# A change to a kernel

A Trainium2 kernel in Tile for eight cores. Each change is traced through the code before it is run; then its result is given, and at the end why.

## The inputs

From the reference program:

~~~python
D_MODEL = 1024
BATCH = 1
SEQ = 1024
DEPTH = 1
DN_HEADS = 8
DN_HEAD_DIM = 128
DN_WIDTH = DN_HEADS * DN_HEAD_DIM
CONV_K = 4
CHUNK = 64
S5_WIDTH = D_MODEL // 2
S5_GROUP = 16
S5_GROUPS = S5_WIDTH // S5_GROUP
S5_STATE = 64
EPS = 1e-6
IN_COLS = 4 * DN_WIDTH + 2 * DN_HEADS + 2 * S5_WIDTH + 2 * D_MODEL
kernel_name = 'hybrid_deltanet_s5_adaln_block'
_drawn_inputs = setup_float32
def setup_float32(seed: int = 0) -> dict:
    key = jax.random.key(0)
    ks = jax.random.split(key, 24)
    nrm = jax.random.normal
    L_, D_ = DEPTH, D_MODEL
    dt_dn = jnp.exp(jax.random.uniform(ks[4], (L_, DN_HEADS), minval=np.log(1e-3), maxval=np.log(1e-1)))
    lam_re = -0.5 + 0.01 * nrm(ks[8], (L_, S5_GROUPS, S5_STATE))
    lam_im = jnp.broadcast_to(np.pi * jnp.arange(S5_STATE, dtype=jnp.float32), (L_, S5_GROUPS, S5_STATE))
    return {
        'x': nrm(ks[0], (BATCH, SEQ, D_)),
        'c': nrm(ks[1], (BATCH, D_)),
        'w_ada': nrm(ks[2], (L_, D_, 3 * D_)) * (0.5 * D_ ** -0.5),
        'b_ada': 0.01 * nrm(ks[3], (L_, 3 * D_)),
        'w_in': nrm(ks[5], (L_, D_, IN_COLS)) * D_ ** -0.5,
        'dn_conv_w': nrm(ks[6], (L_, CONV_K, 3 * DN_WIDTH)) * CONV_K ** -0.5,
        'dn_a_log': jnp.log(jax.random.uniform(ks[7], (L_, DN_HEADS), minval=1.0, maxval=16.0)),
        'dn_dt_bias': dt_dn + jnp.log(-jnp.expm1(-dt_dn)),
        'dn_norm_w': 1.0 + 0.02 * nrm(ks[9], (L_, DN_HEAD_DIM)),
        'w_proj_a': nrm(ks[10], (L_, DN_WIDTH, D_)) * DN_WIDTH ** -0.5,
        's5_lambda_re': lam_re,
        's5_lambda_im': lam_im,
        's5_log_dt': jax.random.uniform(ks[11], (L_, S5_GROUPS), minval=np.log(1e-3), maxval=np.log(1e-1)),
        's5_b_re': nrm(ks[12], (L_, S5_GROUPS, S5_STATE, S5_GROUP)) * (2 * S5_GROUP) ** -0.5,
        's5_b_im': nrm(ks[13], (L_, S5_GROUPS, S5_STATE, S5_GROUP)) * (2 * S5_GROUP) ** -0.5,
        's5_c_re': nrm(ks[14], (L_, S5_GROUPS, S5_GROUP, S5_STATE)) * S5_STATE ** -0.5,
        's5_c_im': nrm(ks[15], (L_, S5_GROUPS, S5_GROUP, S5_STATE)) * S5_STATE ** -0.5,
        's5_d': nrm(ks[16], (L_, S5_WIDTH)),
        's5_glu_w': nrm(ks[17], (L_, S5_WIDTH, S5_WIDTH)) * S5_WIDTH ** -0.5,
        's5_glu_b': 0.01 * nrm(ks[18], (L_, S5_WIDTH)),
        'w_proj_b': nrm(ks[19], (L_, S5_WIDTH, D_)) * S5_WIDTH ** -0.5,
        'w_out': nrm(ks[20], (L_, D_, D_)) * D_ ** -0.5,
        'final_norm_w': 1.0 + 0.02 * nrm(ks[21], (D_,)),
    }
def setup_float32(seed=0):
    import zlib
    import numpy as np
    out = dict(_drawn_inputs(seed))
    spreads = {}
    factors = {'b_ada': 8.0,
     'dn_norm_w': 22.071,
     's5_lambda_re': 64.0,
     's5_lambda_im': 43.816,
     's5_log_dt': 54.088,
     's5_b_re': 54.088,
     's5_b_im': 62.424,
     's5_c_re': 54.032,
     's5_c_im': 60.472,
     's5_glu_b': 64.0,
     'final_norm_w': 7.864,
     's5_glu_w': 3.725}
    for name, (base, spread) in spreads.items():
        noise = np.random.default_rng([zlib.crc32(name.encode()), seed]).standard_normal(out[name].shape)
        drawn = base * np.exp(spread * noise) if base else spread * noise
        out[name] = __import__('jax').numpy.asarray(drawn.astype(out[name].dtype))
    for name, factor in factors.items():
        out[name] = (out[name] * factor).astype(out[name].dtype)
    return out
def setup_inputs():
    return {k: jnp.asarray(v).astype(jnp.bfloat16) for k, v in setup_float32(0).items()}
~~~

## The kernel

This version passes the check below. Parts that the changes do not touch are left out, as marked.

~~~python
import math
import numpy as np
import concourse.bass as bass
import concourse.tile as tile
from concourse import mybir
from concourse.libnrt import PhysicalAddress, get_dma_mask_from_physical, logical_to_physical_core_id
BF = mybir.dt.bfloat16
F32 = mybir.dt.float32
ALU = mybir.AluOpType
AF = mybir.ActivationFunctionType
# ... lines 11 to 17 stand in the diff
]
NWARM = 13
ENGINES = {mybir.EngineType.PE, mybir.EngineType.Activation, mybir.EngineType.DVE, mybir.EngineType.Pool}
ALL = ("core_a", "core_b", "hbm")
def input_shard_spec():
    return {
        "w_ada": (None, None, ALL),
        "b_ada": (None, ALL),
        "dn_a_log": (None, ALL),
        "dn_dt_bias": (None, ALL),
        "s5_lambda_re": (None, ALL, None),
        "s5_lambda_im": (None, ALL, None),
        "s5_log_dt": (None, ALL),
        "s5_b_re": (None, ALL, None, None),
        "s5_b_im": (None, ALL, None, None),
        "s5_c_re": (None, ALL, None, None),
        "s5_c_im": (None, ALL, None, None),
        "s5_d": (None, ALL),
    }
def _np_bf(a):
    import ml_dtypes
    return np.ascontiguousarray(a).astype(ml_dtypes.bfloat16)
def _consts():
    i = np.arange(128)
    ident = np.eye(128, dtype=np.float32)
    triu = (i[:, None] <= i[None, :]).astype(np.float32)
    masks = []
    for b in (1, 2, 4, 8, 16, 32, 64):
        j, c = i[:, None], i[None, :]
        blk = (j // (2 * b) == c // (2 * b)) & (j % (2 * b) < b) & (c % (2 * b) >= b)
        masks.append(ident - blk.astype(np.float32))
# ... lines 49 to 63 left out
def kernel(tc: tile.TileContext, ins: dict, outs: list) -> None:
# ... lines 65 to 72 left out
    V, S, G, T, SY = nc.vector, nc.scalar, nc.gpsimd, nc.tensor, nc.sync
    from contextlib import ExitStack
    with ExitStack() as es:
        sb_ = es.enter_context(tc.tile_pool(name="sb", bufs=1))
# ... lines 77 to 81 left out
            def tile(self, sh, dt, name):
                return sb_.tile(sh, dt, name=name, tag=share.get(name, name))
        sb = _Pool()
# ... lines 85 to 89 left out
        def ps(dt=F32, n=512):
            return pb.tile([128, n], dt, name="ps", tag="ps")
        def psa(dt=F32, n=512):
            return pa.tile([128, n], dt, name="psa", tag="psa")
        def psz(sh, dt=F32):
            return pz.tile(sh, dt, name="psz", tag="psz")
# ... lines 96 to 103 left out
        S.dma_start(out=cT[:], in_=ins["c"][0].rearrange("(p k) -> p k", p=128))
        wada = sb.tile([128, 8, 384], BF, name="wada")
        SY.dma_start(out=wada[:], in_=ins["w_ada"][0].rearrange("(p k) n -> p k n", p=128))
        bada = sb.tile([128, 3], BF, name="bada")
        S.dma_start(out=bada[:], in_=ins["b_ada"][0].rearrange("(j p) -> p j", p=128), allow_slow_non_contiguous=True)
        ca = sb.tile([128, 512], BF, name="ca")
        S.dma_start(out=ca[:], in_=ca_d[:, :])
        identb = ca[:, 0:128]
        S.preload_act_table_set("natural_log_exp_and_others")
        xt = sb.tile([128, 8, 1024], BF, name="xt")
        xv = ins["x"][0].rearrange("(a p) c -> p a c", p=128)
        for a in range(0, 8, 2):
            SY.dma_start(out=xt[:, a : a + 2, :], in_=xv[:, a : a + 2, :])
# ... lines 117 to 135 left out
        G.dma_start(out=LP[:, 0:64], in_=ins["s5_lambda_re"][0])
        G.dma_start(out=LP[:, 64:128], in_=ins["s5_lambda_im"][0])
        G.dma_start(out=LP[:, 144:145], in_=ins["s5_log_dt"][0].unsqueeze(1))
        G.dma_start(out=LP[:, 128:144], in_=ins["s5_d"][0].rearrange("(g i) -> g i", g=4))
        adb = sb.tile([128, 2], BF, name="adb")
        G.dma_start(out=adb[:, 0:1], in_=ins["dn_a_log"][0].partition_broadcast(128))
        G.dma_start(out=adb[:, 1:2], in_=ins["dn_dt_bias"][0].partition_broadcast(128))
# ... lines 143 to 164 left out
        G.memset(epsc[:], EPS)
        hpi = sb.tile([128, 1], F32, name="hpi")
        G.memset(hpi[:], 0.5 * math.pi)
        nhalf = s8("nhalf")
        G.memset(nhalf[:], -0.5)
# ... lines 170 to 179 left out
        psm = psz([128, 4])
        for j in range(3):
            for k in range(8):
                T.matmul(psm[:, j : j + 1], lhsT=wada[:, k, j * 128 : j * 128 + 128], rhs=cT[:, k : k + 1], start=k == 0, stop=k == 7)
        mymod = sb.tile([128, 3], F32, name="mymod")
        TT(out=mymod[:], in0=psm[:, 0:3], in1=bada[:], op=ALU.add)
        (recv,) = ccm.sems
        inc = ccm.remote_dma_broadcast_einops(mod[:], mymod[:], remote_sem=recv, repeat="R p f -> S p R f")
        ccm.wait_inc(recv, inc, acquire=[mod[:]])
# ... lines 189 to 191 left out
        warm = psz([128, 384])
        for i in range(NWARM):
            T.matmul(warm[:], lhsT=wada[:, 0, 0:128], rhs=wada[:, 1, :], start=True, stop=True)
        ss, rs = s8("ss"), s8("rs")
        dg = sb.tile([128, 8, 128], BF, name="dg")
        hT = sb.tile([128, 8, 1024], BF, name="hT")
        tp = {}
        def stat(a):
            junk = sb.tile([128, 1024], BF, name="junk%d" % (a % 2))
            if a % 2 == 0:
                S.activation(out=junk[:], in_=xt[:, a, :], func=AF.Square, accum_out=ss[:, a : a + 1])
            else:
                V.scalar_tensor_tensor(out=junk[:], in0=xt[:, a, :], scalar=1.0, in1=xt[:, a, :], op0=ALU.mult, op1=ALU.mult, accum_out=ss[:, a : a + 1])
        def rsd(hf, part):
            a4 = slice(hf * 4, hf * 4 + 4)
            if part:
                for b in range(hf * 4, hf * 4 + 4):
                    V.tensor_scalar(out=dg[:, b, :], in0=identb, scalar1=rs[:, b : b + 1], scalar2=None, op0=ALU.mult)
                return
            S.activation(out=rs[:, a4], in_=ss[:, a4], func=AF.Ln, scale=1.0 / 1024, bias=epsc[:])
            S.activation(out=rs[:, a4], in_=rs[:, a4], func=AF.Exp, scale=-0.5)
        def xtr(hf, k):
            p = tp[hf, k] = psa() if hf or k % 6 < 4 else ps()
            for a4 in range(4):
                a = hf * 4 + a4
                T.matmul(p[:, a4 * 128 : a4 * 128 + 128], lhsT=xt[:, a, k * 128 : k * 128 + 128], rhs=dg[:, a, :], start=True, stop=True)
        def xev(hf, k):
            o = hT[:, k, hf * 512 : hf * 512 + 512]
            p = tp.pop((hf, k))
            if k % 2 == 0:
                S.activation(out=o, in_=p[:], func=AF.Identity, scale=sc1[:, k : k + 1], bias=modf[:, k : k + 1])
            else:
                V.tensor_scalar(out=o, in0=p[:], scalar1=sc1[:, k : k + 1], scalar2=modf[:, k : k + 1], op0=ALU.mult, op1=ALU.add)
# ... lines 225 to 237 left out
        plp = psz([128, 4, 4])
        i4 = identb[0:4, 0:4]
        LX = sb.tile([4, 384], BF, name="LX")
        G.tensor_copy(out=LX[:, 0:256].rearrange("p (a e f) -> p a e f", a=2, e=2), in_=LP[:, 0:128].rearrange("p (a f) -> p a f", a=2).unsqueeze(2).to_broadcast([4, 2, 2, 64]))
        G.tensor_copy(out=LX[:, 256:384].rearrange("p (e f) -> p e f", e=8), in_=LP[:, 128:144].unsqueeze(1).to_broadcast([4, 8, 16]))
# ... lines 243 to 246 left out
        S.copy(out=pls[:], in_=plp[:])
        li, dcol = pls[:, 1, :], pls[:, 2, :]
        lr, dt_, lrdt, phi, phi8, hph = (st(n) for n in ("lr", "dt_", "lrdt", "phi", "phi8", "hph"))
        G.tensor_scalar(out=lr[:], in0=pls[:, 0, :], scalar1=-1e-4, scalar2=None, op0=ALU.min)
        S.activation(out=dt_[:], in_=pls[:, 3, :], func=AF.Exp)
        G.tensor_tensor(out=phi[:], in0=li, in1=dt_[:], op=ALU.mult)
        G.tensor_tensor(out=lrdt[:], in0=lr[:], in1=dt_[:], op=ALU.mult)
        G.tensor_scalar(out=phi[:], in0=phi[:], scalar1=1.0 / TWO_PI, scalar2=None, op0=ALU.mult)
        lp = st("lp", (128, 4, 16))
        G.tensor_tensor(out=lp[:], in0=lrdt[:].unsqueeze(2).to_broadcast([128, 4, 16]), in1=pw.unsqueeze(1).to_broadcast([128, 4, 16]), op=ALU.mult)
        def frac(dst, src, sh):
            r_ = sb.tile([128] + sh, F32, name="fr%d" % int(np.prod(sh)))
            G.tensor_scalar(out=r_[:], in0=src, scalar1=MAG, scalar2=-MAG, op0=ALU.add, op1=ALU.add)
            G.tensor_tensor(out=dst, in0=src, in1=r_[:], op=ALU.subtract)
        frac(phi[:], phi[:], [4])
        G.tensor_scalar(out=phi8[:], in0=phi[:], scalar1=8.0, scalar2=None, op0=ALU.mult)
        frac(phi8[:], phi8[:], [4])
        G.tensor_scalar(out=hph[:], in0=phi[:], scalar1=0.5, scalar2=None, op0=ALU.mult)
        ang = st("ang", (128, 4, 144))
        G.tensor_tensor(out=ang[:, :, 0:16], in0=phi[:].unsqueeze(2).to_broadcast([128, 4, 16]), in1=pw.unsqueeze(1).to_broadcast([128, 4, 16]), op=ALU.mult)
        G.tensor_tensor(out=ang[:, :, 16:144], in0=phi8[:].unsqueeze(2).to_broadcast([128, 4, 128]), in1=iota1.unsqueeze(1).to_broadcast([128, 4, 128]), op=ALU.mult)
        frac(ang[:], ang[:], [4, 144])
        V.tensor_scalar(out=sc1[:], in0=modf[:, 8:16], scalar1=1.0, scalar2=None, op0=ALU.add)
        xev(0, 0)
        xev(0, 1)
        rsd(1, 1)
        xtr(0, 6)
        xtr(0, 7)
        for k in range(2, 4):
            xev(0, k)
            xtr(1, k - 2)
        for k in range(4, 8):
            xev(0, k)
            if k >= 6:
                xtr(1, k - 4)
        for k in range(4):
            xev(1, k)
            xtr(1, k + 4)
        pu = [ps(), None]
        pk_ = [None, None]
        def pj(p, w, hf, m=128, mid=None):
            for k in range(8):
                T.matmul(p[0:m, :], lhsT=w[:, k, 0:m], rhs=hT[:, k, hf * 512 : hf * 512 + 512], start=k == 0, stop=k == 7)
                if k == 3 and mid:
                    mid()
        pj(pu[0], wub, 0, 80)
        for k in range(4, 8):
# ... lines 294 to 303 stand in the diff
        G.memset(cz[:, :, :, 0:1], 0.0)
        bas = sb.tile([80, 1024], F32, name="bas")
        uT = sb.tile([64, 8, 128], BF, name="uT")
        u_d = dr.tile([8, 16, 4, 128], BF, name="u_d")
        U = sb.tile([128, 4, 128], BF, name="U")
        def uev(hf, p):
            V.tensor_copy(out=bas[64:80, hf * 512 : hf * 512 + 512], in_=p[64:80, :])
            S.copy(out=uT[:, :, hf * 64 : hf * 64 + 64].rearrange("p s b -> p b s"), in_=p[0:64, :].rearrange("p (b s) -> p b s", s=8))
        B12 = st("B12", (128, 2, 4, 16))
        Ca = sb.tile([64, 2, 128], BF, name="Ca")
        C12 = sb.tile([128, 2, 4, 16], BF, name="C12")
        fab = st("fab", (128, 4, 144))
        V.tensor_copy(out=Ca[:, 0, 0:64], in_=Cn[:, 0, :])
        V.tensor_scalar(out=Ca[:, 0, 64:128], in0=Cn[:, 1, :], scalar1=-1.0, scalar2=None, op0=ALU.mult)
        V.tensor_scalar(out=Ca[:, 1, 0:64], in0=Cn[:, 1, :], scalar1=-1.0, scalar2=None, op0=ALU.mult)
        V.tensor_scalar(out=Ca[:, 1, 64:128], in0=Cn[:, 0, :], scalar1=-1.0, scalar2=None, op0=ALU.mult)
        triub = sb.tile([128, 128], BF, name="triub")
        V.tensor_copy(out=triub[:], in_=triuf)
        uev(0, pu[0])
        pcw = psz([128, 12], BF)
        T.transpose(pcw[:], cw12[:], identb[0:12, 0:12])
        cwf = sb.tile([128, 12], F32, name="cwf")
        V.tensor_copy(out=cwf[:], in_=pcw[:])
        pB = psz([128, 2, 64])
        selT, selB, selN = ca[0:64, 128:256], ca[0:64, 192:320], ca[0:64, 320:448]
        Bre, Bim = Bs[:, 0].rearrange("p g i -> p (g i)"), Bs[:, 1].rearrange("p g i -> p (g i)")
        T.matmul(pB[:, 0, :], lhsT=selT, rhs=Bre, start=True, stop=False)
        T.matmul(pB[:, 0, :], lhsT=selB, rhs=Bim, start=False, stop=True)
        T.matmul(pB[:, 1, :], lhsT=selN, rhs=Bim, start=True, stop=False)
        T.matmul(pB[:, 1, :], lhsT=selB, rhs=Bre, start=False, stop=True)
        order = {"q": 0, "k": 1, "v": 2}
        cdg = sb.tile([128, 3, 4, 128], BF, name="cdg")
        def mkdiag(eng, b):
            for j in range(4):
                eng.tensor_scalar(out=cdg[:, b, j, :], in0=identb, scalar1=cwf[:, 3 * j + b : 3 * j + b + 1], scalar2=None, op0=ALU.mult)
        mkdiag(V, 1)
        S.copy(out=B12[:].rearrange("p a g i -> p a (g i)"), in_=pB[:])
        V.scalar_tensor_tensor(out=fab[:], in0=ang[:], scalar=-1.0, in1=ang[:], op0=ALU.mult, op1=ALU.max)
        pu[1] = ps()
# ... lines 343 to 345 left out
        def zinit(L):
            for g in range(2):
                G.tensor_copy(out=Zl[L][g][:], in_=identb.unsqueeze(1).to_broadcast([128, 4, 128]))
# ... lines 349 to 354 left out
        G.tensor_copy(out=hown[:], in_=hT[:, :, bass.ds(pid * 128, 128)])
        dgg = sb.tile([128, 8, 128], BF, name="dgg")
        for k in range(8):
            G.tensor_scalar(out=dgg[:, k, :], in0=identb, scalar1=modf[:, 16 + k : 17 + k], scalar2=0.5, op0=ALU.mult, op1=ALU.mult)
        wgb = sb.tile([128, 8, 1024], BF, name="wgb")
        for k in range(0, 8, 4):
            SY.dma_start(out=wgb[:, k : k + 4, :], in_=winv[:, k : k + 4, 6160:7184])
        wzb = sb.tile([128, 8, 512], BF, name="wzb")
        SY.dma_start(out=wzb[:], in_=winv[:, :, 4624:5136])
        glw = sb.tile([128, 4, 512], BF, name="glw")
        SY.dma_start(out=glw[:], in_=ins["s5_glu_w"][0].rearrange("(k p) c -> p k c", p=128))
        wpb = sb.tile([128, 4, 1024], BF, name="wpb")
        SY.dma_start(out=wpb[:], in_=ins["w_proj_b"][0].rearrange("(k p) c -> p k c", p=128))
        xo = sb.tile([128, 1024], BF, name="xo")
        SY.dma_start(out=xo[:], in_=ins["x"][0, bass.ds(pid * 128, 128), :])
        fnw = sb.tile([128, 1024], BF, name="fnw")
        SY.dma_start(out=fnw[:], in_=ins["final_norm_w"][:].partition_broadcast(128))
# ... lines 372 to 378 left out
        def hproj(w, hf, cell):
            cell.append(ps())
            for k in range(8):
                T.matmul(cell[0][:], lhsT=w[:, k, :], rhs=hT[:, k, hf * 512 : hf * 512 + 512], start=k == 0, stop=k == 7)
                if k == 3:
                    yield 1
        def gen_pre(nm):
            for hf in range(2):
                c_ = []
                yield from hproj(win[nm], hf, c_)
                yield 2
                S.copy(out=pre[nm][:, 3 + hf * 512 : 515 + hf * 512], in_=c_[0][:])
                yield 0
        def gen_conv(nm):
            for hf in range(2):
                p = conv(nm, hf, ps)
                yield 2
                silu(nm, hf, p)
                yield 0
# ... lines 398 to 405 left out
        def gen_kt():
            pk = psz([128, 1024], BF)
            for c in range(8):
                T.transpose(pk[:, c * 128 : c * 128 + 128], kr[:, c * 128 : c * 128 + 128], identb)
            yield
            for c in range(4):
                S.activation(out=KA[0][:, c, 0:128], in_=pk[:, c * 128 : c * 128 + 128], func=AF.Identity, scale=kds[:, c : c + 1])
            yield
            for c in range(4, 8):
                S.activation(out=KA[1][:, c - 4, 0:128], in_=pk[:, c * 128 : c * 128 + 128], func=AF.Identity, scale=kds[:, c : c + 1])
            yield
            for c in range(8):
                S.activation(out=Kb[:, c, :], in_=pk[:, c * 128 : c * 128 + 128], func=AF.Identity, scale=kbs[:, c : c + 1])
                if c == 3:
                    yield
        def gen_dt():
            for g in range(2):
                p = psz([128, 512])
                for c4 in range(4):
                    T.matmul(p[:, c4 * 128 : c4 * 128 + 128], lhsT=DD[:, g * 4 + c4, :], rhs=identb, start=True, stop=False)
                    T.matmul(p[:, c4 * 128 : c4 * 128 + 128], lhsT=identb, rhs=identb, start=False, stop=True)
                yield
                S.copy(out=DT[:, g * 4 : g * 4 + 4, :].rearrange("p c d -> p (c d)"), in_=p[:])
        def gen_kq():
            for g in range(2):
                p = psz([128, 512])
# ... lines 432 to 434 left out
                yield
                TT(out=KA[g][:, :, 128:256], in0=r3(p), in1=DT[:, g * 4 : g * 4 + 4, :], op=ALU.mult)
        def gen_qn():
            S.activation(out=sqq[:], in_=qr[:], func=AF.Square)
            TT(out=qd[:], in0=qr[:], in1=EB[:], op=ALU.mult)
            yield
        def gen_qn2():
            psq = psz([128, 8])
            for c in range(8):
                T.matmul(psq[:, c : c + 1], lhsT=sqq[:, c * 128 : c * 128 + 128], rhs=ones[:, 0:1], start=True, stop=True)
            V.tensor_scalar(out=eq[:], in0=psq[:], scalar1=EPS, scalar2=128.0 * EPS, op0=ALU.add, op1=ALU.mult)
            yield
        def gen_vt():
            pv = psz([128, 1024], BF)
            for c in range(8):
                T.transpose(pv[:, c * 128 : c * 128 + 128], act["v"][:, c * 128 : c * 128 + 128], identb)
            yield
            for c in range(4):
                S.activation(out=Vb[:, c, :], in_=pv[:, c * 128 : c * 128 + 128], func=AF.Identity, scale=rk[:, c : c + 1])
            TT(out=Vb[:, 4:8, :], in0=pv[:, 512:1024].rearrange("p (c d) -> p c d", c=4), in1=rk[:, 4:8].unsqueeze(2).to_broadcast([128, 4, 128]), op=ALU.mult)
        def gen_z():
            for hf in range(2):
                c_ = []
                yield from hproj(win["z"], hf, c_)
                yield 2
                S.activation(out=zs[:, hf * 512 : hf * 512 + 512], in_=c_[0][:], func=AF.Silu)
                yield 0
# ... lines 462 to 464 left out
        def gen_gate(n):
            p = ps()
            for m in range(4):
                for k in range(8):
                    w_ = wga[n][:, k, m * 128 : m * 128 + 128] if n < 2 else wgb[:, k, n % 2 * 512 + m * 128 : n % 2 * 512 + m * 128 + 128]
                    T.matmul(p[:, m * 128 : m * 128 + 128], lhsT=w_, rhs=hown[:, k, :], start=k == 0, stop=k == 7)
                if m % 2:
                    yield 2 if m == 3 else 1
            S.activation(out=tg[:, n * 512 : n * 512 + 512], in_=p[:], func=AF.Tanh, scale=0.5)
        def gen_zb():
            p = ps()
            for m in range(4):
                for k in range(8):
                    T.matmul(p[:, m * 128 : m * 128 + 128], lhsT=wzb[:, k, m * 128 : m * 128 + 128], rhs=hown[:, k, :], start=k == 0, stop=k == 7)
                if m % 2:
                    yield 2 if m == 3 else 1
            S.activation(out=zb[:].rearrange("p m t -> p (m t)"), in_=p[:], func=AF.Silu)
        def gen_gB():
            for hf in range(2):
                p = ps()
                for r in range(4):
                    T.matmul(p[:, r * 128 : r * 128 + 128], lhsT=ones[:], rhs=dgg[:, hf * 4 + r, :], start=True, stop=True)
                if hf:
                    yield 2
                S.copy(out=gB[:, hf * 512 : hf * 512 + 512], in_=p[:])
        wts = {}
        def gen_wo():
            wts["wo"] = [sb.tile([128, 8, 512], BF, name="wo%d" % i) for i in range(2)]
            for i in range(2):
                SY.dma_start(out=wts["wo"][i][:], in_=ins["w_out"][0].rearrange("(k p) c -> p k c", p=128)[:, :, 512 * i : 512 * i + 512])
            return
            yield
        def gen_wpa():
            wts["wpa"] = sb.tile([128, 8, 1024], BF, name="wpa")
            for k in range(0, 8, 4):
                SY.dma_start(out=wts["wpa"][:, k : k + 4, :], in_=ins["w_proj_a"][0].rearrange("(k p) c -> p k c", p=128)[:, k : k + 4, :])
            return
            yield
# ... lines 503 to 512 left out
        def F(n=1):
# ... lines 514 to 525 left out
        pba = psz([128, 8, 16])
# ... lines 527 to 529 left out
        pk_[0] = ps()
        pj(pk_[0], win["k"], 0, 128, mid)
        pk_[1] = ps()
# ... lines 533 to 537 left out
        V.tensor_copy(out=dtf[:], in_=adb[:, 1:2])
        av, ax, g_ = s8("av"), s8("ax"), s8("g_")
        V.tensor_scalar(out=av[:], in0=ba[:, 1, :], scalar1=dtf[:, 0:1], scalar2=None, op0=ALU.add)
        V.scalar_tensor_tensor(out=ax[:], in0=av[:], scalar=-1.0, in1=av[:], op0=ALU.mult, op1=ALU.max)
        nea = sb.tile([128, 1], F32, name="nea")
        S.activation(out=nea[:], in_=adb[:, 0:1], func=AF.Exp)
        S.activation(out=ax[:], in_=ax[:], func=AF.Exp, scale=-1.0)
        S.activation(out=ax[:], in_=ax[:], func=AF.Ln, bias=1.0)
        V.scalar_tensor_tensor(out=g_[:], in0=av[:], scalar=0.0, in1=ax[:], op0=ALU.max, op1=ALU.add)
        V.tensor_scalar(out=g_[:], in0=g_[:], scalar1=nea[:, 0:1], scalar2=-1.0, op0=ALU.mult, op1=ALU.mult)
        ghl = sb.tile([128, 2, 8], BF, name="ghl")
        V.tensor_copy(out=ghl[:, 0, :], in_=g_[:])
        TT(out=ghl[:, 1, :], in0=g_[:], in1=ghl[:, 0, :], op=ALU.subtract)
        S.copy(out=pre["k"][:, 3:515], in_=pk_[0][:])
        S.copy(out=pre["k"][:, 515:1027], in_=pk_[1][:])
        pc = psz([128, 2, 64], BF)
        for i in range(2):
            T.transpose(pc[:, i, :], Ca[:, i, :], identb[0:64, 0:64])
        V.tensor_copy(out=C12[:], in_=pc[:].rearrange("p a (g o) -> p a g o", g=4))
        fq += [gen_pre("q")]
        pgc = psz([128, 2, 8])
# ... lines 559 to 561 left out
        V.tensor_copy(out=gg[:, 0:2, :], in_=pgc[:])
# ... lines 563 to 565 left out
        S.activation(out=eg[:], in_=gg[:], func=AF.Exp)
# ... lines 567 to 572 left out
        for hf in range(2):
            p = psa()
# ... lines 575 to 579 left out
        pck = [conv("k", hf, psa) for hf in range(2)]
        for hf in range(2):
            S.activation(out=EB[:, hf * 512 : hf * 512 + 512], in_=pgB[hf][:], func=AF.Exp)
        for hf in range(2):
            p = pgB[hf]
            for c4 in range(4):
                c = hf * 4 + c4
                V.scalar_tensor_tensor(out=dD[:, hf, c4 * 128 : c4 * 128 + 128], in0=p[:, c4 * 128 : c4 * 128 + 128], scalar=gc[:, c : c + 1], in1=mskD, op0=ALU.subtract, op1=ALU.add)
            S.activation(out=DD[:, hf * 4 : hf * 4 + 4, :].rearrange("p c d -> p (c d)"), in_=dD[:, hf, :], func=AF.Exp, scale=-1.0)
# ... lines 589 to 591 left out
        for g in range(4):
            V.tensor_scalar(out=ddg[:, g, :], in0=identb, scalar1=dcol[:, g : g + 1], scalar2=None, op0=ALU.mult)
        S.preload_act_table_set("silu_and_others")
        beta = s8("beta")
        S.activation(out=beta[:], in_=ba[:, 0, :], func=AF.Tanh, scale=0.5)
        for hf in range(2):
            silu("k", hf, pck[hf])
        kr, qr = act["k"], act["q"]
        F(3)
        th2 = st("th2")
        S.activation(out=th2[:], in_=lrdt[:], func=AF.Tanh, scale=0.5)
        V.tensor_scalar(out=beta[:], in0=beta[:], scalar1=0.5, scalar2=0.5, op0=ALU.mult, op1=ALU.add)
# ... lines 604 to 616 left out
        for g in range(2):
            h5 = slice(g * 512, g * 512 + 512)
            TT(out=sqk[:, h5], in0=kr[:, h5], in1=kr[:, h5], op=ALU.mult)
            p = psa()
# ... lines 621 to 624 left out
            if g == 0:
                S.activation(out=tab[:, 0], in_=ang[:, :, 0:16], func=AF.Sin, scale=TWO_PI)
                S.activation(out=tab[:, 1], in_=fab[:, :, 0:16], func=AF.Sin, scale=-TWO_PI, bias=hpi[:])
                S.activation(out=shp[:], in_=hph[:], func=AF.Sin, scale=TWO_PI)
        pss = psz([128, 8])
# ... lines 630 to 633 left out
        F(2)
        V.tensor_scalar(out=ssk[:], in0=pss[:], scalar1=EPS, scalar2=None, op0=ALU.add)
        V.reciprocal(out=rk2[:], in_=ssk[:])
        G.tensor_tensor(out=rk[:], in0=ssk[:], in1=nhalf[:], op=ALU.pow)
        G.tensor_tensor(out=rk[:], in0=rk[:], in1=beta[:], op=ALU.mult)
# ... lines 639 to 641 left out
        for g in range(2):
# ... lines 643 to 645 left out
            TT(out=Tm[g][:], in0=Tm[g][:], in1=b4(identb), op=ALU.add)
            TT(out=X[g][:], in0=Tm[g][:], in1=b4(m1T), op=ALU.mult)
            p = psa()
            for c4 in range(4):
                T.matmul(p[:, c4 * 128 : c4 * 128 + 128], lhsT=Tm[g][:, c4, :], rhs=identb, start=True, stop=True)
# ... lines 651 to 653 left out
            F(1)
# ... lines 655 to 671 left out
        G.tensor_scalar(out=t1[:], in0=th2[:], scalar1=-1.0, scalar2=1.0, op0=ALU.mult, op1=ALU.add)
        GT(out=t1[:], in0=t1[:], in1=nones[:], op=ALU.pow)
        G.tensor_scalar(out=em1[:], in0=th2[:], scalar1=2.0, scalar2=None, op0=ALU.mult)
        G.tensor_tensor(out=em1[:], in0=em1[:], in1=t1[:], op=ALU.mult)
        GT(out=t2[:], in0=em1[:], in1=tab[:, 1, :, 8], op=ALU.mult)
        GT(out=t3[:], in0=shp[:], in1=shp[:], op=ALU.mult)
        G.tensor_scalar(out=abm[:], in0=t3[:], scalar1=-2.0, scalar2=None, op0=ALU.mult)
        G.tensor_tensor(out=abm[:], in0=abm[:], in1=t2[:], op=ALU.add)
        GT(out=t1[:], in0=lr[:], in1=lr[:], op=ALU.mult)
        GT(out=t2[:], in0=li, in1=li, op=ALU.mult)
        GT(out=den[:], in0=t1[:], in1=t2[:], op=ALU.add)
        GT(out=den[:], in0=den[:], in1=nones[:], op=ALU.pow)
# ... lines 684 to 686 left out
        GT(out=t1[:], in0=t1[:], in1=t2[:], op=ALU.add)
# ... lines 688 to 699 left out
        GT(out=fai[:], in0=u1[:], in1=u2[:], op=ALU.add)
        FA = lambda t: t[:].unsqueeze(3).to_broadcast(sh4)
        BB = lambda i: B12[:, i].unsqueeze(2).to_broadcast(sh4)
        CB = lambda i: C12[:, i].unsqueeze(2).to_broadcast(sh4)
        AB = lambda t: t[:, :, 8:16].unsqueeze(3).to_broadcast(sh4)
        GT(out=w1[:], in0=FA(far), in1=BB(0), op=ALU.mult)
        GT(out=w2[:], in0=FA(fai), in1=BB(1), op=ALU.mult)
        GT(out=Grev[:, :, 0:8, :], in0=w1[:], in1=w2[:], op=ALU.add)
        GT(out=w1[:], in0=CB(0), in1=AB(ar), op=ALU.mult)
        GT(out=w2[:], in0=CB(1), in1=AB(ai), op=ALU.mult)
        GT(out=CL[:, 0], in0=w1[:], in1=w2[:], op=ALU.add)
        def gen_s5d():
            S.activation(out=ctab[:], in_=fab[:, :, 16:144], func=AF.Sin, scale=-TWO_PI, bias=hpi[:])
            S.activation(out=stab[:], in_=ang[:, :, 16:144], func=AF.Sin, scale=TWO_PI)
            yield
            TT(out=w3[:], in0=FA(fai), in1=BB(0), op=ALU.mult)
            yield
            TT(out=w4[:], in0=FA(far), in1=BB(1), op=ALU.mult)
            yield
            TT(out=G2[:], in0=w3[:], in1=w4[:], op=ALU.subtract)
            yield
            TT(out=w3[:], in0=CB(1), in1=AB(ar), op=ALU.mult)
            yield
            TT(out=w4[:], in0=CB(0), in1=AB(ai), op=ALU.mult)
            GT(out=CL[:, 1], in0=w3[:], in1=w4[:], op=ALU.subtract)
        dq = [gen_s5d()]
        def D(n=1):
            while n > 0 and dq:
                try:
                    next(dq[0])
                    n -= 1
                except StopIteration:
                    dq.pop(0)
# ... lines 733 to 739 stand in the diff
            pw_ = psz([128, 1024], BF)
            for g in range(4):
                T.transpose(pw_[:, g * 128 : g * 128 + 128], Grev[:, g, 0:8, :].rearrange("p a b -> p (a b)"), identb)
                T.transpose(pw_[:, 512 + g * 128 : 640 + g * 128], G2[:, g].rearrange("p a b -> p (a b)"), identb)
            S.copy(out=WB[:].rearrange("p a g d -> p (a g d)"), in_=pw_[:])
            pt8 = psz([128, 512])
            for g in range(4):
                T.matmul(pt8[:, g * 128 : g * 128 + 128], lhsT=ddg[:, g, :], rhs=identb, start=True, stop=False)
                for t in range(8):
                    T.matmul(pt8[:, g * 128 + t * 16 : g * 128 + t * 16 + 16], lhsT=Grev[:, g, 7 - t : 15 - t, :].rearrange("p a b -> p (a b)"), rhs=C12[:, 0, g, :], start=False, stop=t == 7)
            yield
            S.copy(out=T8[:].rearrange("p g d -> p (g d)"), in_=pt8[:])
            pv1 = psz([128, 512])
            for g in range(4):
                T.matmul(pv1[:, g * 128 : g * 128 + 128], lhsT=WB[:, 0, g, :], rhs=U[:, g, :], start=True, stop=True)
            yield
            TT(out=wv[:], in0=g3(pv1), in1=ctab[:], op=ALU.mult)
            pv2 = psz([128, 512])
            for g in range(4):
                T.matmul(pv2[:, g * 128 : g * 128 + 128], lhsT=WB[:, 1, g, :], rhs=U[:, g, :], start=True, stop=True)
            yield
            TT(out=wv2[:], in0=g3(pv2), in1=stab[:], op=ALU.mult)
            GT(out=wv[:], in0=wv[:], in1=wv2[:], op=ALU.add)
            yield
            for g in range(4):
                V.tensor_tensor_scan(out=zz[:, g, :], data0=mg[:, g, 15:16].to_broadcast([128, 128]), data1=wv[:, g, :], initial=0.0, op0=ALU.mult, op1=ALU.add)
            yield
            TT(out=cz[:, 0, :, 1:129], in0=zz[:], in1=ctab[:], op=ALU.mult)
            GT(out=cz[:, 1, :, 1:129], in0=zz[:], in1=stab[:], op=ALU.mult)
            yield
            py = psz([128, 512])
            for g in range(4):
                o = py[:, g * 128 : g * 128 + 128]
                T.matmul(o, lhsT=T8[:, g, :], rhs=U[:, g, :], start=True, stop=False)
                T.matmul(o, lhsT=CL[:, 0, g].rearrange("p a b -> p (a b)"), rhs=cz[:, 0, g, 0:128], start=False, stop=False)
                T.matmul(o, lhsT=CL[:, 1, g].rearrange("p a b -> p (a b)"), rhs=cz[:, 1, g, 0:128], start=False, stop=True)
            yield
            S.copy(out=yc[:], in_=py[:])
            S.activation(out=f3(ya), in_=py[:], func=AF.Square)
            yield
            V.tensor_scalar(out=f3(ya), in0=f3(ya), scalar1=0.044715, scalar2=1.0, op0=ALU.mult, op1=ALU.add)
            GT(out=f3(ya), in0=f3(ya), in1=yc[:], op=ALU.mult)
            yield
            S.activation(out=f3(ya), in_=f3(ya), func=AF.Tanh, scale=math.sqrt(2.0 / math.pi))
            yield
# ... lines 785 to 798 stand in the diff
                if mq and next(mq[0], 1) == 1:
                    mq.pop()
        fq += [gen_z(), gen_wpa(), gen_gB(), gen_gate(0), gen_gate(1), gen_wo(), gen_gate(2), gen_gate(3), gen_zb()]
        slots = {(1, 0): "FK", (1, 1): "FKD", (2, 0): "FK", (2, 1): "FDK", (3, 0): "FDK", (3, 1): "FKD", (4, 0): "FDK", (4, 1): "FKD", (5, 0): "FM", (5, 1): "EM", (6, 0): "M", (6, 1): "M"}
        def slot(L, h):
            for ch in slots[L, h]:
                {"K": K, "D": D, "M": M, "F": F, "E": lambda n: E()}[ch](1)
        for L in range(1, 7):
            b = 1 << L
            n = 64 // b
            def half(t, e):
                return t.rearrange("p c (n t b) -> p c n t b", t=2, b=b)[:, :, :, e, :]
            def half1(t, e):
                return t.rearrange("p (n t b) -> p n t b", t=2, b=b)[:, :, e, :]
            p1, p2 = [], []
            for g in range(2):
                p = psa(F32, 256)
                for c in range(4):
                    T.matmul(p[:, c * 64 : c * 64 + 64], lhsT=Tm[g][:, c, :], rhs=half1(XT[g][:, c, :], 1), start=True, stop=True)
                TT(out=half(Zl[L][g][:], 1), in0=p[:].rearrange("p (c n b) -> p c n b", c=4, b=b), in1=half1(lev[L], 1).unsqueeze(1).to_broadcast([128, 4, n, b]), op=ALU.mult)
            slot(L, 0)
            for g in range(2):
                Z = Zl[L][g]
                if L < 6:
                    pt = psa(F32, 256)
                    for c in range(4):
                        T.matmul(pt[:, c * 64 : c * 64 + 64], lhsT=X[g][:, c, :], rhs=half1(Z[:, c, :], 1), start=True, stop=True)
                    V.tensor_copy(out=half(XT[g][:], 1), in_=pt[:].rearrange("p (c n b) -> p c n b", c=4, b=b))
                p = psa(F32, 256)
                for c in range(4):
                    T.matmul(p[:, c * 64 : c * 64 + 64], lhsT=Z[:, c, :], rhs=half1(X[g][:, c, :], 0), start=True, stop=True)
                S.copy(out=half(X[g][:], 0), in_=p[:].rearrange("p (c n b) -> p c n b", c=4, b=b))
# ... lines 831 to 836 left out
        def PH1(c2):
            g, q2 = c2 // 2, c2 % 2 * 2
            p = psa()
            for i in range(2):
                T.matmul(p[:, i * 256 : i * 256 + 256], lhsT=X[g][:, q2 + i, :], rhs=KA[g][:, q2 + i, :], start=True, stop=True)
            (V.tensor_copy if c2 % 2 == 0 else S.copy)(out=PH[g][:, q2 : q2 + 2, :].rearrange("p c d -> p (c d)"), in_=p[:])
        def NR1(c2):
            g, q2 = c2 // 2, c2 % 2 * 2
            p = psa()
# ... lines 846 to 852 left out
        F(1)
        NR1(0)
        M(1)
        NR1(1)
        F(1)
        M(1)
        nwf = sb.tile([128, 1], F32, name="nwf")
        V.tensor_copy(out=nwf[:], in_=nw[:])
        glh = sb.tile([128, 4], F32, name="glh")
        V.tensor_scalar(out=glh[:], in0=glb[:], scalar1=0.5, scalar2=None, op0=ALU.mult)
        Sb = sb.tile([128, 8, 128], BF, name="Sb")
        Sf = [sb.tile([128, 128], F32, name="Sf%d" % i) for i in range(2)]
        sso, rr = s8("sso"), s8("rr")
        ozT = sb.tile([128, 1024], BF, name="ozT")
        po_, ots = {}, {}
        def SC(c):
            g, c4 = c // 4, c % 4
            p = psz([128, 128])
            T.matmul(p[:], lhsT=PH[g][:, c4, 0:128], rhs=Vb[:, c, :], start=True, stop=c == 0)
            if c > 0:
                T.matmul(p[:], lhsT=NT[:, c, :], rhs=Sb[:, c, :], start=False, stop=True)
                V.scalar_tensor_tensor(out=Sb[:, c + 1, :], in0=Sf[c % 2][:], scalar=egl[:, c : c + 1], in1=p[:], op0=ALU.mult, op1=ALU.add)
                V.scalar_tensor_tensor(out=Sf[(c + 1) % 2][:], in0=Sf[c % 2][:], scalar=egl[:, c : c + 1], in1=p[:], op0=ALU.mult, op1=ALU.add)
            else:
                V.tensor_copy(out=Sb[:, 1, :], in_=p[:])
                V.tensor_copy(out=Sf[1][:], in_=p[:])
        def O1(c):
            g, c4 = c // 4, c % 4
            po = po_[c] = psa(F32, 128)
            T.matmul(po[:], lhsT=PH[g][:, c4, 128:256], rhs=Vb[:, c, :], start=True, stop=c == 0)
            if c > 0:
                T.matmul(po[:], lhsT=R_[:, c, :], rhs=Sb[:, c, :], start=False, stop=True)
            sq = wk.tile([128, 128], BF, name="osq", tag="osq")
            S.activation(out=sq[:], in_=po[:], func=AF.Square, accum_out=sso[:, c : c + 1])
        def O1b(c):
            V.tensor_scalar(out=rr[:, c : c + 1], in0=sso[:, c : c + 1], scalar1=1.0 / 128, scalar2=eq[:, c : c + 1], op0=ALU.mult, op1=ALU.add)
            G.tensor_tensor(out=rr[:, c : c + 1], in0=rr[:, c : c + 1], in1=nhalf[:, c : c + 1], op=ALU.pow)
        def O2(c):
            ot = ots[c] = wk.tile([128, 128], BF, name="ot", tag="ot", bufs=3)
            S.activation(out=ot[:], in_=po_[c][:], func=AF.Identity, scale=rr[:, c : c + 1])
        def O3(c):
            pt = psa(BF, 128)
# ... lines 895 to 901 stand in the diff
        for c in range(8):
            if c < 7:
                SC(c)
            if c == 0:
                NR1(2)
                NR1(3)
            if c >= 2:
# ... lines 909 to 955 stand in the diff
            sl = slice(n * 512, n * 512 + 512)
            p = psa()
            for m in range(4):
                for h in range(8):
                    T.matmul(p[:, m * 128 : m * 128 + 128], lhsT=wpa[:, h, n * 512 + m * 128 : n * 512 + m * 128 + 128], rhs=ozr[:, h, :], start=h == 0, stop=h == 7)
            V.scalar_tensor_tensor(out=mB[:, sl], in0=tg[:, sl], scalar=1.0, in1=p[:], op0=ALU.add, op1=ALU.mult)
        def yB(n):
            sl = slice(n * 512, n * 512 + 512)
            p = psa()
            for m in range(4):
                for k in range(4):
                    T.matmul(p[:, m * 128 : m * 128 + 128], lhsT=wpb[:, k, n * 512 + m * 128 : n * 512 + m * 128 + 128], rhs=yz[:, k, :], start=k == 0, stop=k == 3)
            t_ = sb.tile([128, 512], F32, name="mt%d" % n)
            V.scalar_tensor_tensor(out=t_[:], in0=tg[:, 1024 + n * 512 : 1536 + n * 512], scalar=1.0, in1=p[:], op0=ALU.add, op1=ALU.mult)
            TT(out=mrg[:, n * 4 : n * 4 + 4, :].rearrange("p m t -> p (m t)"), in0=t_[:], in1=mB[:, sl], op=ALU.add)
        yA(0)
        wsc(1, 0)
        yB(0)
# ... lines 974 to 999 stand in the diff
        W = 1024 // NP
        with tc.collective(replica_groups=RG, shared_outs=[every[:]], sems=NP) as cc:
            for arm in tc.SwitchCoreId([mybir.EngineType.Pool, mybir.EngineType.SP], n=256):
                r = arm.logical % 8
                phys = [logical_to_physical_core_id(arm.logical - r + i, arm.node_id_4, trn_type="TRN2") for i in range(8)]
                masks = [get_dma_mask_from_physical(p_, phys[0]) for p_ in phys]
                dst = PhysicalAddress.from_phys(phys[0], node_id=arm.node_id_4)
                if r:
                    for i in range(NP):
                        w = slice(i * W, i * W + W)
                        cc.remote_dma(every[:, r, w], yo[:, w], remote_sem=cc.sems[i], pid=dst.pnc, routing_id=dst.rid, dma_engine_mask=masks[r])
                else:
                    cc.wait_entry_barrier(synchronizes=[every[:]])
                    for i in range(NP):
                        w = slice(i * W, i * W + W)
                        cc.wait_inc(cc.sems[i], sum(bin(m).count("1") for m in masks[1:]), acquire=[every[:, 1:8, w]])
                    for i in range(2):
                        w = slice(i * 512, i * 512 + 512)
                        SY.dma_start(out=out[0][0:128, w], in_=yo[:, w])
                    for i in range(NP):
                        w = slice(i * W, i * W + W)
                        SY.dma_start(out=out[0].rearrange("(r p) c -> p r c", p=128)[:, 1:8, w], in_=every[:, 1:8, w])
~~~

## The check

Each version is built for the chip and then run in the instruction-level simulator with its race detector on. The run must end, and the outputs must be finite and agree with the reference within bounds. A version can fail by a data race, a semaphore race, a deadlock, NaN or inf, wrong values, a read of memory that it has not written, or a refusal by the build. The simulator fills memory that was never written with NaN and refuses most reads of bytes that still belong to an earlier tile. Tile gives a tile its slot at its first write; tiles of one tag take their slots in the order in which the code first writes them, while other ready work may be reordered; a deadlock over slots is found when the kernel is built. The race detector takes semaphore waits and drains, with what follows from them, as order. Queue order serves between TensorE's matmuls and transposes, except in the row-tile case below; on another engine it does not order a compute instruction's write after an earlier compute instruction's read, whatever the distance. It also counts as data races, when nothing orders them, two engines on one PSUM bank and 32-partition quadrant, reads included; two matmuls from different row tiles of one tiling mode into one bank and quadrant; and two Pool instructions in which different Q7 cores both read or both write the same 16 partitions, the cores being counted from each operand's start partition. A wait on an engine's compute instruction covers its earlier compute instructions. Most reads of SBUF or PSUM bytes last written under another tensor's name are refused, padding included.

## Change 1, to the kernel above

~~~diff
--- before.py
+++ after.py
@@ -11,7 +11,7 @@
 EPS = 1e-6
 RG = [list(range(8))]
 SHARE = [
-    ("xt", "wgb"), ("wga0", "wo0"), ("wga1", "wo1"), ("hT", "wpa", "every"), ("wada", "wzb"),
+    ("xt", "wgb", "qf"), ("wga0", "wo0"), ("wga1", "wo1"), ("hT", "wpa", "every"), ("wada", "wzb"),
     ("ang", "PH0", "mB"), ("tab", "PH1"), ("fr576", "fab"), ("w1", "NT"), ("w2", "R_"), ("w3", "Sb"), ("w4", "ozT"),
     ("dD", "gB"), ("pre_k", "wv", "mrg"), ("pre_q", "wv2", "mT"), ("pre_v", "zz", "yo"), ("dg", "ya"), ("cdg", "yc"),
     ("win_k", "gys"), ("win_q", "gyr"), ("win_v", "ozr"), ("sq_k", "sq_q"), ("cg", "gy"), ("wub", "yz"), ("uT", "gy8"), ("junk0", "zs"), ("junk1", "Vb"), ("DD", "mt0"), ("EB", "mt1"),
@@ -294,10 +294,10 @@
             xev(1, k)
         mg = st("mg", (128, 4, 16))
         S.activation(out=mg[:], in_=lp[:], func=AF.Exp)
-        E_ = sb.tile([128, 8, 176], BF, name="E_")
+        E_ = sb.tile([128, 4, 176], BF, name="E_")
         G.memset(E_[:], 0.0)
-        for c0 in (48, 112):
-            G.tensor_copy(out=E_[:, :, c0 : c0 + 16], in_=identb.rearrange("p (t o) -> p t o", t=8))
+        for e in range(2):
+            G.tensor_copy(out=E_[:, :, 48 + 64 * e : 64 + 64 * e], in_=identb.rearrange("p (t e o) -> p t e o", t=4, e=2)[:, :, e, :])
         Grev = sb.tile([128, 4, 15, 16], BF, name="Grev")
         G.memset(Grev[:, :, 8:15, :], 0.0)
         cz = sb.tile([128, 2, 4, 129], BF, name="cz")
@@ -733,7 +733,7 @@
         wv, wv2, zz, ya = (st(n, (128, 4, 128)) for n in ("wv", "wv2", "zz", "ya"))
         yc = sb.tile([128, 512], F32, name="yc")
         gy = sb.tile([128, 4, 128], BF, name="gy")
-        gys = sb.tile([128, 8, 128], BF, name="gys")
+        gys = sb.tile([128, 8, 64], BF, name="gys")
         g3 = lambda p: p[:].rearrange("p (g b) -> p g b", g=4)
         f3 = lambda t: t[:].rearrange("p g b -> p (g b)")
         def gen_s5m():
@@ -785,14 +785,13 @@
             V.tensor_scalar(out=f3(ya), in0=f3(ya), scalar1=0.5, scalar2=0.5, op0=ALU.mult, op1=ALU.add)
             TT(out=f3(gy), in0=f3(ya), in1=yc[:], op=ALU.mult)
             yield
-            gv = gys[:].rearrange("p a b -> p (a b)").rearrange("p (b s) -> p s b", s=8)
-            for h in range(2):
-                pg = psz([128, 512])
-                for t in range(4 * h, 4 * h + 4):
-                    for g in range(4):
-                        T.matmul(pg[:, t % 4 * 128 : t % 4 * 128 + 128], lhsT=E_[:, t, 48 - 16 * g : 176 - 16 * g], rhs=gy[:, g, :], start=g == 0, stop=g == 3)
-                (S.copy if h == 0 else V.tensor_copy)(out=gv[:, 4 * h : 4 * h + 4, :], in_=pg[:].rearrange("p (s b) -> p s b", s=4))
-                yield
+            gv = gys[:].rearrange("p a b -> p (a b)").rearrange("p (b t) -> p t b", t=4)
+            pg = psz([128, 512])
+            for t in range(4):
+                for g in range(4):
+                    T.matmul(pg[:, t * 128 : t * 128 + 128], lhsT=E_[:, t, 48 - 16 * g : 176 - 16 * g], rhs=gy[:, g, :], start=g == 0, stop=g == 3)
+            V.tensor_copy(out=gv, in_=pg[:].rearrange("p (t b) -> p t b", t=4))
+            yield
         mq = [gen_s5m()]
         def M(n=1):
             for _ in range(n):
@@ -895,7 +894,7 @@
             T.transpose(pt[:], ots[c][:], identb)
             V.scalar_tensor_tensor(out=ozT[:, c * 128 : c * 128 + 128], in0=pt[:], scalar=nwf[:, 0:1], in1=zs[:, c * 128 : c * 128 + 128], op0=ALU.mult, op1=ALU.mult)
         ozr = sb.tile([128, 8, 128], BF, name="ozr")
-        gyr = sb.tile([128, 8, 128], BF, name="gyr")
+        gyr = sb.tile([128, 8, 64], BF, name="gyr")
         xst = ExitStack()
         ccx = xst.enter_context(tc.collective(replica_groups=RG, shared_outs=[gyr[:], ozr[:]], sems=2))
         gy_in, oz_in = ccx.sems
@@ -909,47 +908,56 @@
                 O2(c - 2)
             if c >= 3:
                 O3(c - 3)
+            if c == 6:
+                M(99)
+            inc0 = ccx.remote_dma_broadcast_einops(gyr[:], gys[:], remote_sem=gy_in, rearrange="R P S F -> S P R F")
             O1(c)
             E()
             O1b(c)
             F(1)
             M(2 if c == 1 else 1)
-        M(99)
-        inc0 = ccx.remote_dma_broadcast_einops(gyr[:], gys[:], remote_sem=gy_in, rearrange="R P S F -> S P R F")
+        ccx.wait_inc(gy_in, inc0, acquire=[gyr[:]])
         O2(6)
+        gy8 = sb.tile([128, 4, 128], BF, name="gy8")
+        gyv = gy8[:].rearrange("p m (b s) -> p s m b", s=2)
+        for e in range(2):
+            for sx in range(2):
+                V.tensor_copy(out=gyv[64 * e : 64 * e + 64, sx], in_=gyr[64 * sx : 64 * sx + 64].rearrange("p (m e) b -> p e m b", e=2)[:, e])
+        pgl = ps()
+        def glu(m):
+            for k in range(4):
+                T.matmul(pgl[:, m * 128 : m * 128 + 128], lhsT=glw[:, k, m * 128 : m * 128 + 128], rhs=gy8[:, k, :], start=k == 0, stop=k == 3)
         O3(5)
         O2(7)
+        glu(0)
         O3(6)
+        glu(1)
         O3(7)
         inc1 = ccx.remote_dma_broadcast_einops(ozr[:], ozT[:].rearrange("p (s f) -> p s f", s=8), remote_sem=oz_in, rearrange="R P S F -> S P R F")
-        ccx.wait_inc(gy_in, inc0, acquire=[gyr[:]])
+        glu(2)
+        glu(3)
+        sg = sb.tile([128, 4, 128], BF, name="sg")
+        for m in range(4):
+            S.activation(out=sg[:, m, :], in_=pgl[:, m * 128 : m * 128 + 128], func=AF.Tanh, scale=0.5, bias=glh[:, m : m + 1])
         ccx.wait_inc(oz_in, inc1, acquire=[ozr[:]])
         xst.close()
         F(99)
+        S.preload_act_table_set("natural_log_exp_and_others")
         wo, wpa = wts["wo"], wts["wpa"]
         def wsc(i, k, tt=TT):
             tt(out=wo[i][:, k : k + 4, :], in0=wo[i][:, k : k + 4, :], in1=gB[:, 512 * i : 512 * i + 512].unsqueeze(1).to_broadcast([128, 4, 512]), op=ALU.mult)
         wsc(1, 4, G.tensor_tensor)
-        gy8 = sb.tile([128, 4, 128], BF, name="gy8")
-        gyr4 = gyr[:].rearrange("p (m e) t -> p m e t", e=2)
-        for e in range(2):
-            V.tensor_copy(out=gy8[64 * e : 64 * e + 64], in_=gyr4[64 * e : 64 * e + 64, :, e, :])
-        p = ps()
-        for m in range(4):
-            for k in range(4):
-                T.matmul(p[:, m * 128 : m * 128 + 128], lhsT=glw[:, k, m * 128 : m * 128 + 128], rhs=gy8[:, k, :], start=k == 0, stop=k == 3)
-        sg = sb.tile([128, 4, 128], BF, name="sg")
-        for m in range(4):
-            S.activation(out=sg[:, m, :], in_=p[:, m * 128 : m * 128 + 128], func=AF.Tanh, scale=0.5, bias=glh[:, m : m + 1])
         gz = sb.tile([128, 4, 128], BF, name="gz")
         V.tensor_tensor(out=gz[:], in0=gy8[:], in1=zb[:], op=ALU.mult)
         wsc(0, 0)
         V.tensor_scalar(out=sg[:], in0=sg[:], scalar1=0.5, scalar2=0.5, op0=ALU.mult, op1=ALU.add)
         yz = sb.tile([128, 4, 128], BF, name="yz")
         V.tensor_tensor(out=yz[:], in0=gz[:], in1=sg[:], op=ALU.mult)
-        px = [None, None]
+        px = [None, None, None]
         px[0] = ps()
         T.matmul(px[0][:], lhsT=identb, rhs=xo[:, 0:512], start=True, stop=False)
+        px[1] = ps(F32, 256)
+        T.matmul(px[1][:], lhsT=identb, rhs=xo[:, 512:768], start=True, stop=False)
         mrg = sb.tile([128, 8, 128], BF, name="mrg")
         mB = sb.tile([128, 1024], F32, name="mB")
         def yA(n):
@@ -974,26 +982,34 @@
         yA(1)
         wsc(0, 4)
         yB(1)
-        px[1] = ps()
-        T.matmul(px[1][:], lhsT=identb, rhs=xo[:, 512:1024], start=True, stop=False)
-        s2 = sb.tile([128, 3], F32, name="s2")
+        px[2] = psa(F32, 256)
+        T.matmul(px[2][:], lhsT=identb, rhs=xo[:, 768:1024], start=True, stop=False)
+        pxs = [(0, slice(0, 512)), (1, slice(0, 256)), (1, slice(256, 512))]
+        cols = [slice(0, 512), slice(512, 768), slice(768, 1024)]
+        s2 = sb.tile([128, 4], F32, name="s2")
         jk = wk.tile([128, 1024], BF, name="junk2", tag="junk2", bufs=1)
-        for n in range(2):
-            for k in range(4):
-                T.matmul(px[n][:], lhsT=mrg[:, k, :], rhs=wo[n][:, k, :], start=False, stop=False)
-        for n in range(2):
-            for k in range(4, 8):
-                T.matmul(px[n][:], lhsT=mrg[:, k, :], rhs=wo[n][:, k, :], start=False, stop=k == 7)
-        S.activation(out=jk[:, 0:512], in_=px[0][:], func=AF.Square, scale=1.0 / 32, accum_out=s2[:, 0:1])
-        V.tensor_scalar(out=s2[:, 0:1], in0=s2[:, 0:1], scalar1=EPS, scalar2=None, op0=ALU.add)
-        S.activation(out=jk[:, 512:1024], in_=px[1][:], func=AF.Square, scale=1.0 / 32, accum_out=s2[:, 1:2])
-        rf = sb.tile([128, 1], F32, name="rf")
-        V.tensor_tensor(out=rf[:], in0=s2[:, 0:1], in1=s2[:, 1:2], op=ALU.add)
-        G.tensor_tensor(out=rf[:], in0=rf[:], in1=nhalf[:, 0:1], op=ALU.pow)
+        qf = sb.tile([128, 1024], F32, name="qf")
+        for hf in range(2):
+            for n in range(3):
+                i, w = pxs[n]
+                for k in range(4 * hf, 4 * hf + 4):
+                    T.matmul(px[n][:], lhsT=mrg[:, k, :], rhs=wo[i][:, k, w], start=False, stop=k == 7)
+        for n in range(3):
+            S.activation(out=jk[:, cols[n]], in_=px[n][:], func=AF.Square, scale=1.0 / 32, accum_out=s2[:, n : n + 1])
+        V.scalar_tensor_tensor(out=qf[:, cols[0]], in0=px[0][:], scalar=1.0, in1=fnw[:, cols[0]], op0=ALU.mult, op1=ALU.mult)
+        V.tensor_scalar(out=s2[:, 3:4], in0=s2[:, 0:1], scalar1=s2[:, 1:2], scalar2=EPS, op0=ALU.add, op1=ALU.add)
+        for n in (1, 2):
+            V.scalar_tensor_tensor(out=qf[:, cols[n]], in0=px[n][:], scalar=1.0, in1=fnw[:, cols[n]], op0=ALU.mult, op1=ALU.mult)
+        rf = sb.tile([128, 2], F32, name="rf")
+        S.activation(out=rf[:, 0:1], in_=s2[:, 2:3], func=AF.Ln, bias=s2[:, 3:4])
+        S.activation(out=rf[:, 1:2], in_=rf[:, 0:1], func=AF.Exp, scale=-0.5)
         yo = sb.tile([128, 1024], BF, name="yo")
         for n in range(4):
             sl = slice(n * 256, n * 256 + 256)
-            V.scalar_tensor_tensor(out=yo[:, sl], in0=px[n // 2][:, n % 2 * 256 : n % 2 * 256 + 256], scalar=rf[:, 0:1], in1=fnw[:, sl], op0=ALU.mult, op1=ALU.mult)
+            if n % 2 == 0:
+                V.tensor_scalar(out=yo[:, sl], in0=qf[:, sl], scalar1=rf[:, 1:2], scalar2=None, op0=ALU.mult)
+            else:
+                S.activation(out=yo[:, sl], in_=qf[:, sl], func=AF.Identity, scale=rf[:, 1:2])
         every = sb.tile([128, 8, 1024], BF, name="every")
         ms.close()
         NP = 4
~~~

### Trace

1. Hunks in order.
- SHARE: "qf" joins the tag of "xt" and "wgb".
- `E_`: 8x176 becomes 4x176, filled by two strided Pool copies.
- `gys`: [128,8,128] becomes [128,8,64], still on the tag ("win_k", "gys").
- `gen_s5m` tail: one PSUM tile `pg` instead of two, with a single copy and a single yield.
- `gyr`: becomes [128,8,64], still on the tag of "win_q".
- The `for c in range(8)` loop: gains `if c == 6: M(99)` and an `inc0 = ...broadcast` line. After the loop, the `gy_in` wait, the `gy8` unpack and the GLU matmuls move earlier, and the act-table preload is added.
- Output: `px` becomes three tiles (512, 256 and 256 columns), one from `psa`. `qf` and a wider `s2` appear, `rf` comes from Ln and Exp, and `yo` is split between two engines.

2. `E_` numbers. The identity column is 32t+16e+o, placed at 48+64e+o. The window starts at 48-16g, so the output partition is 64e+16g+o. It takes gy row 16(2t+e)+o, which is time 8b+2t+e of channel 16g+o.
- For t=0, g=0 the window is 48:176. For t=3, g=3 it is 0:128. Both lie inside 176 columns.
- Non-diagonal columns come from `G.memset(E_[:], 0.0)`.
- Each window holds both 16-column blocks: for g=3 they land at 48 and 112. The map is complete.

3. `pg` and `gv`. `pg` has 4x128 fp32 columns, which is 2 KiB, one bank. The flat `gys` index is 4b+t, so 512 elements fill [8,64]. Block a is b//16, and the offset f is 4(b%16)+t. The time inside a destination's 128 steps is 2f+e, with e in the partition half. Shapes on both sides of the copy are [128,4,128].

4. Unpack. `gyr[64 * sx : 64 * sx + 64]` holds parity sx of every source core R=2m+e. It goes to `gyv[64 * e : 64 * e + 64, sx]`, meaning partition 64e+channel, tile m, time 2f+sx. That is the same channel order as the removed copy. Each copy has a single SBUF input, so the two-input quadrant hazard that the Trainium skill describes under "VectorE: DVE Perf Modes" does not arise.

5. Loop body. The added lines are, at their printed indentation:
`            if c == 6:`
`                M(99)`
`            inc0 = ccx.remote_dma_broadcast_einops(gyr[:], gys[:], remote_sem=gy_in, ...)`
The third line stands at the depth of `if` and of `O1(c)`, not of `M(99)`. Python therefore runs it for c = 0, 1, ..., 7: eight broadcasts in place of one. Question: has `gys` been written when c=0 reaches it?

6. Who writes `gys`. The only printed writer is `V.tensor_copy(out=gv, ...)`, near the end of `gen_s5m`. Counting the yields:
- 1 after pt8, 2 after pv1, 3 after pv2, 4 after the wv add, 5 after the scan, 6 after cz;
- 7 after py, 8 after the Square, 9 after the yc product, 10 after Tanh, 11 after gy.

The write of `gys` falls in the 12th call of M.

7. Calls of M before the loop. The slots give "FM" at (5,0), "EM" at (5,1), "M" at (6,0) and "M" at (6,1), assuming slot(L, 1) is called in the omitted lines: four. The two `M(1)` after `F(1)` make six. In the loop, `M(2 if c == 1 else 1)` stands after the broadcast.
- At c=0 the broadcast is traced after 6 calls: the generator is at the cz step and `gys` has no writer.
- c=0 brings 7 calls, c=1 brings 9, c=2 brings 10, c=3 brings 11, and c=4 brings 12.
- The write is thus traced at the end of trip 4. The broadcasts of c=0 to 4 read `gys` before it, and those of c=5, 6 and 7 come after.

Lines 831 to 836 and 846 to 852 are omitted. Six further hidden calls would be needed to alter this, and none is printed.

8. Consequence of the early read. Dependencies are recorded from the trace, so a read with no earlier writer has nothing to wait for. No later instruction of trip 0 can move the write in front of it. The bytes are those of the slot shared with `win_k`, last written as weights under that other name, or the tile has no slot yet because no first write has occurred. Most reads of bytes under another tensor's name are refused. This fault lies on every schedule.

9. Does the later side repair it? `ccx.wait_inc(gy_in, inc0, acquire=[gyr[:]])` stands once after the loop, with the `inc0` of trip 7. Eight broadcasts raise `gy_in` on every receiver and write `gyr` eight times. If the wait's threshold is one broadcast's count, an early one can meet it while later ones still write `gyr`. If it counts cumulatively, the values would end right. How the collective helper totals increments is not printed, so this remains a second, possible fault, behind the unwritten read.

10. `qf`. It takes 4096 bytes against 16384 for `xt` and `wgb`. The last `wgb` reads are in `gen_gate(2)` and `gen_gate(3)`, drained ahead of the first write of `qf`. Slot order xt, wgb, qf matches code order.

11. `px`. `px[1]` uses `wo[1]` columns 0:256 and `px[2]` uses 256:512. The seeds from `xo` are 512:768 and 768:1024. Each group sits in its own tile, so no `start=True` clears another's bits. `px[0]`, `px[1]` and `pgl` are three `ps` tiles, as `p`, `px[0]` and `px[1]` were. The reads of `px` by S and V are ordered by Tile per bank, and each V instruction has one PSUM tensor input.

12. Norm. `s2[:, 3:4]` is s2[0]+s2[1]+EPS, and Ln adds it as bias to s2[2]. Exp of -0.5 times that gives the inverse root. All four columns are written before they are read. `natural_log_exp_and_others` holds both functions, as the Trainium skill says under "ScalarE: Activation LUTs".

13. Weighing. Layout, GLU, PSUM and norm work out. The broadcast at loop depth does not: trip 0 sends `gys` about six generator steps before its first write. That is certain on every schedule, and it precedes the repeated-increment hazard on `gy_in`. The expected first failure is a refused read of unwritten or foreign bytes. The build stumbling on a tile with no slot, or a semaphore complaint, is the less likely form.

Verdict before the run: it reads memory that it has not written, or goes out of bounds (chance of passing: 3 in 100).

### Result

The version read memory that it had not written, or went out of bounds.

~~~text
concourse.bass_interp.WorkerFailure: Worker process crashed during simulation: 1 (exit code 1), 3 (exit code 1), 4 (exit code 1), 5 (exit code 1), 6 (exit code 1), 7 (exit code 1)
Worker 1 raised RuntimeError: Attempt to read data for sbuf tensor gys_854 (id: 173) accessed memory that's potentially conflicting with
- win_k_143 (line 83, id: 14)
(The other workers' errors are in this exception's `raised`, and on stderr.)
~~~

## Trying a fix

Step 5 found it, with steps 7 and 8 placing it: worker 1's `gys_854` (id 173) is the source of the loop-level broadcast, and `win_k_143` (line 83, id 14) holds the bytes. The `inc0` line belongs beside `M(99)`, which also removes step 9's seven extra sends.

~~~diff
--- before.py
+++ after.py
@@ -911,5 +911,5 @@
             if c == 6:
                 M(99)
-            inc0 = ccx.remote_dma_broadcast_einops(gyr[:], gys[:], remote_sem=gy_in, rearrange="R P S F -> S P R F")
+                inc0 = ccx.remote_dma_broadcast_einops(gyr[:], gys[:], remote_sem=gy_in, rearrange="R P S F -> S P R F")
             O1(c)
             E()
~~~

At c = 6 the generator is exhausted, so `gys` has its copy before the only broadcast reads it, and `gy_in` gains one broadcast's count, the one announced to `wait_inc`. No tile is added. What the crash may have hidden is the rest of the change: the earlier act-table preload and the time order in `gy8`. Both trace cleanly. Chance of passing: 87 in 100.

The patched version passed the check.

The run confirms that the refusal is gone and that the check found nothing behind it; the patched version was not run on a chip. The patch cures the fault: it moves one line under `if c == 6:`, adds no wait and keeps the whole change. It gives up no overlap that the change needed. No other printed place has the slip.

## Why change 1 failed

The deciding rule, from the check's text, is that most reads of bytes last written under another tensor's name are refused. Dependencies follow the traced order, so a later write cannot serve an earlier read. Before the change, the send stood once after the loop, directly behind `M(99)`.

The refusal is the simulator's; by the code, a chip would push `win_k` bytes into every peer's `gyr`. The single `wait_inc` declares only the last call's `inc0`, while eight sends each add to `gy_in`, so the unpack could start on early counts. Harm is what the code implies; not run on a chip.

The trace in hindsight. The forecast before the change's run was right. Steps 5 to 8 decided it, and they hold. The result settles step 8's alternative, "or the tile has no slot yet": the read reached the simulator and met another tensor's bytes. Which trip's send was caught is not printed; trip 0 is likely.

The count of six M calls before the loop includes two made through `slot(L, 1)`, whose call is not printed, as step 7 admits.

Step 9's doubt about `gy_in` is real. No run tested it alone, and the patched version, with one send, lacks it.

To carry over. When a send is moved into a loop beside a new `if`, check its indentation, count how often it runs, and confirm that the buffer's first write is traced before the first send, above all when the buffer shares a tag with an earlier tile.
